# A change to a kernel

A Trainium2 kernel in raw Bass. Each change is traced through the code before it is run; then its result is given, and at the end why.

## The inputs

From the reference program:

~~~python
D_MODEL = 2048
BATCH = 1
SEQ = 512
DEPTH = 1
CTX_LEN = 256
GRID_W = 64
N_DIR = 2
D_MIX = D_MODEL
SSD_WIDTH = D_MIX // 2
GDN_WIDTH = D_MIX - SSD_WIDTH
SSD_HEAD_DIM = 64
SSD_HEADS = SSD_WIDTH // SSD_HEAD_DIM
SSD_GROUPS = 2
SSD_HEADS_PER_GROUP = SSD_HEADS // SSD_GROUPS
SSD_STATE = 128
SSD_CONV_DIM = SSD_WIDTH + 2 * SSD_GROUPS * SSD_STATE
GDN_HEAD_DIM = 128
GDN_HEADS = GDN_WIDTH // GDN_HEAD_DIM
GDN_CONV_DIM = 3 * GDN_WIDTH
CONV_K = 5
CHUNK = 128
EPS = 1e-6
OFF_XBC = D_MIX
OFF_DT = OFF_XBC + SSD_CONV_DIM
OFF_QKV = OFF_DT + N_DIR * SSD_HEADS
OFF_BETA = OFF_QKV + GDN_CONV_DIM
OFF_ALPHA = OFF_BETA + N_DIR * GDN_HEADS
IN_DIM = OFF_ALPHA + N_DIR * GDN_HEADS
DEPTH_2 = 2
N_MEM = 256
W_MEM = D_MODEL // 4
W_CONV = (D_MODEL - W_MEM) // 2
W_DIFF = D_MODEL - W_MEM - W_CONV
W_MIX = W_CONV + W_DIFF + W_MEM
CONV_GROUP_DIM = 128
CONV_GROUPS = W_CONV // CONV_GROUP_DIM
CONV_WIDTH = 3
DIFF_V_DIM = 128
DIFF_HALF_DIM = 64
MEM_HEAD_DIM = 128
def setup_inputs(seed=0):
    out = dict(first_inputs(seed))
    for name, value in second_inputs(seed + 1).items():
        if name != "x":
            out[name + "_2"] = value
    return out
def setup_inputs(seed=0):
    import zlib
    import numpy as np
    out = dict(_drawn_inputs(seed))
    spreads = {}
    factors = {'c_ctx': 3.634,
     'b_ada': 3.205,
     'conv_ssd_b': 5.177,
     'ssd_d': 3.224,
     'ssd_norm_w': 2.763,
     'gdn_norm_w': 4.775,
     'conv_b_2': 6.095,
     'diff_q_norm_g_2': 7.679,
     'diff_k_norm_g_2': 8.0,
     'lambda_k2_2': 5.373,
     'diff_head_norm_g_2': 7.5,
     'mem_norm_g_2': 8.0,
     'mem_q_norm_g_2': 8.0,
     'mem_k_norm_g_2': 8.0}
    for name, (base, spread) in spreads.items():
        noise = np.random.default_rng([zlib.crc32(name.encode()), seed]).standard_normal(out[name].shape)
        drawn = base * np.exp(spread * noise) if base else spread * noise
        out[name] = jnp.asarray(drawn.astype(out[name].dtype))
    for name, factor in factors.items():
        out[name] = (out[name] * factor).astype(out[name].dtype)
    return out
~~~

## The kernel

This version passes the check below. Parts that the changes do not touch are left out, as marked.

~~~python
import numpy as np
import concourse.bass as bass
from concourse import mybir
from contextlib import ExitStack
F32 = mybir.dt.float32
F32R = mybir.dt.float32r
BF16 = mybir.dt.bfloat16
ACT = mybir.ActivationFunctionType
ALU = mybir.AluOpType
AX = mybir.AxisListType
P = 128
D = 2048
KT = D // P
LAT, CTX = 512, 256
TOK = LAT + CTX
EPS = 1e-6
# ... lines 17 to 35 left out
DH, MH = W_DIFF // P, W_MEM // P
# ... lines 37 to 106 left out
def modulate(nc, dr, cols, ident, x_sb, rs):
# ... lines 108 to 112 left out
    with Phase(nc, "ada") as ph:
        st = Stream(ph, banks=False, uk=KT // 4, deep=4, slots=4)
# ... lines 115 to 126 left out
        squared, var_ready, root_ready, diag_ready, rs_done = (ph.sem(n) for n in ("squared", "var_ready", "root_ready", "diag_ready", "rs_done"))
        c_loaded, rows_loaded, x_loaded = ph.sem("c_loaded"), ph.sem("rows_loaded"), [ph.sem(f"x_loaded{j}") for j in range(2)]
# ... lines 129 to 153 left out
        with nc.Block() as block:
# ... lines 155 to 164 left out
            def _(pool):
                def load(n):
                    src, t = tiles[n]
                    pool.dma_start(xin[:, n % 2, :], src[0, t * P:(t + 1) * P, :]).then_inc(x_loaded[n % 2], 16)
# ... lines 169 to 180 left out
                for n in range(2, len(tiles)):
                    pool.wait_ge(x_turned, 4 * (n - 1))
                    pool.wait_ge(squared, n - 1)
# ... lines 184 to 191 left out
            def _(pe):
# ... lines 193 to 195 left out
                def turn_rows(b, s):
                    pe.wait_ge(row_ready, b + 1)
                    pe.sem_inc(passed, 1)
# ... lines 199 to 201 left out
                def body(b0, j, n, dst):
                    pe.wait_ge(x_loaded[j], (n - j) * 8 + 16)
# ... lines 204 to 209 left out
                    for q in range(BT):
# ... lines 211 to 213 left out
                        for u in range(st.U):
# ... lines 215 to 220 left out
                            mm.then_inc(st.unit_done, 1)
# ... lines 222 to 236 left out
            def _(act):
# ... lines 238 to 243 left out
                def body(b0, j, n, dst):
                    for q in range(BT):
                        first = q == 0 and type(b0) is int and b0 == 0
                        st.split_hi(act, b0 + q, (b0 + (q + 1)) * 16, first=first)
                        if q == 0:
# ... lines 249 to 252 left out
                            act.activation(square[:], xin[:, j, :], ACT.Square, accum_out=root[:, bass.ds(n, 1)]).then_inc(squared, 1)
# ... lines 254 to 257 left out
            def _(dve):
# ... lines 259 to 270 left out
                def take(b, s):
                    dve.wait_ge(st.unit_done, b * st.U + st.U)
# ... lines 273 to 287 left out
                dve.wait_ge(squared, NTL)
                dve.tensor_scalar(root[:], root[:], 1.0 / D, EPS, ALU.mult, ALU.add).then_inc(var_ready, 1)
# ... lines 290 to 306 left out
class Stream:
    def __init__(self, ph, ctx=True, banks=True, uk=KT // 2, deep=2, slots=2):
# ... lines 309 to 314 left out
        self.unit_done, self.bank_free = ph.sem("unit_done"), ph.sem("bank_free")
        self.lat = [[ph.pb(f"lat{s}{m}") for m in range(2)] for s in range(2)] if banks else None
        self.ctx = [ph.pb(f"ctx{s}") for s in range(2)] if banks and ctx else None
    def load(self, sp, b, pieces, first=False):
# ... lines 319 to 325 left out
    def split_hi(self, act, b, loaded, n=256, first=False, pieces=1, units=None):
        for j in units or range(self.U):
            act.wait_ge(self.w_loaded[j % self.deep], loaded + j // self.deep * (16 * pieces))
            if not first or j >= self.slots:
                act.wait_ge(self.unit_done, b * self.U + (j - self.slots + 1))
# ... lines 331 to 336 left out
    def products(self, pe, b, s, u_hi, u_lo, tiles=2, lat=True, ctx=True, u_ready=None):
        pe.wait_ge(self.bank_free, b + 1)
        for j in range(self.U):
# ... lines 340 to 353 left out
            mm.then_inc(self.unit_done, 1)
class Norm:
    def __init__(self, ph, src, T, outs, x, cols, modulated=False, rs=None):
# ... lines 357 to 360 left out
            self.sq, self.ones, self.rs = ph.sb("sq", [P, 2, T]), ph.sb("ones", [P, P]), ph.sb("rs", [P, T])
        self.sc = ph.sb("sc", [P, sum(len(segs) for _, _, segs in outs), KT])
        self.banks = [(0, LAT if T > LAT else T)] + ([(LAT, CTX)] if T > LAT else [])
        self.pss = None if self.given else [ph.pb(f"pss{i}") for i in range(len(self.banks))]
        self.ones_loaded, self.x_loaded = ph.sem("ones_loaded"), [ph.sem(f"x_loaded{g}") for g in range(4)]
        self.sq_ready, self.sq_used, self.var_ready = ph.sem("sq_ready"), ph.sem("sq_used"), ph.sem("var_ready")
        self.root_ready, self.scaled, self.moved = ph.sem("root_ready"), ph.sem("scaled"), ph.sem("moved")
        self.round_ready, self.scale_ready, self.u_ready = ph.sem("round_ready"), ph.sem("scale_ready"), ph.sem("u_ready")
    def load(self, sp, dr):
        if not self.given:
            sp.dma_start(self.ones[:], dr.consts[:, C_ONES:C_ONES + P]).then_inc(self.ones_loaded, 16)
        for g in range(4 if self.src is not None else 0):
            x_v = self.src.rearrange("(k p) t -> p k t", p=P)
            sp.dma_start(self.x[:, 4 * g:4 * g + 4, :], x_v[:, 4 * g:4 * g + 4, 0:self.T]).then_inc(self.x_loaded[g], 16)
    def on_act(self, act):
        for k in range(0 if self.given else KT):
            if self.src is not None and k % 4 == 0:
                act.wait_ge(self.x_loaded[k // 4], 16)
            if k >= 2:
                act.wait_ge(self.sq_used, k - 1)
            act.activation(self.sq[:, k % 2, :], self.x[:, k, :], ACT.Square).then_inc(self.sq_ready, 1)
# ... lines 382 to 385 left out
        for k in range(KT):
            act.wait_ge(self.scaled, k + 1)
            n = 0
            for i, (u_hi, _, segs) in enumerate(self.outs):
# ... lines 390 to 396 left out
                if segs[0][3] is not None:
                    op.then_inc(self.moved, 1)
                    act.wait_ge(self.moved, k + 1)
# ... lines 400 to 410 left out
    def on_dve(self, dve):
# ... lines 412 to 443 left out
        for k in range(KT):
            if self.given and self.src is not None and k % 4 == 0:
                dve.wait_ge(self.x_loaded[k // 4], 16)
# ... lines 447 to 450 left out
def project(nc, dr, cols, x_sb, rs):
# ... lines 452 to 459 left out
    with Phase(nc, "proj") as ph:
        u_hi, u_lo = ph.sb("u_hi", [P, KT, TOK], F32R), ph.sb("u_lo", [P, KT, TOK], F32R)
        st = Stream(ph, uk=KT // 4)
# ... lines 463 to 473 left out
        with nc.Block() as block:
# ... lines 475 to 483 left out
            def _(pool):
# ... lines 485 to 487 left out
                for n, (nb, _, ctx, _, _, _, out) in enumerate(SEGS):
                    T = TOK if ctx else LAT
                    with pool.Fori(0, nb) as i:
                        for m in range(2):
                            pool.wait_ge(out_ready[m], i + (BASE[n] + 1 - m))
                            pool.dma_start(out[bass.ds(i * 256 + m * P, P), :], obuf[:, m, 0:T]).then_inc(stored[m], 16)
# ... lines 494 to 504 left out
            def _(act):
# ... lines 506 to 508 left out
                def epilogue(n, i, c, following=True):
# ... lines 510 to 514 left out
                    act.wait_ge(st.unit_done, b * st.U + st.U)
                    for m in range(2):
                        if wcol is None:
                            act.activation(obuf[:, m, 0:LAT], st.lat[s][m][:], ACT.Silu).then_inc(out_ready[m], 1)
# ... lines 519 to 539 left out
                act.wait_ge(st.unit_done, st.U)
# ... lines 541 to 554 left out
            def _(dve):
                def taps(n, i, c):
                    nb, _, ctx, wcol, step, bcol, _ = SEGS[n]
                    if wcol is None:
                        dve.wait_ge(out_ready[1], i * 2 + (BASE[n] + c))
                        dve.sem_inc(st.bank_free, 1)
# ... lines 561 to 579 left out
                    dve.drain().then_inc(st.bank_free, 1)
                dve.sem_inc(st.bank_free, 2)
# ... lines 582 to 586 left out
                dve.sem_inc(st.bank_free, 1)
# ... lines 588 to 602 left out
def decays(nc, dr, tq, ident):
    with Phase(nc, "dec") as ph:
# ... lines 605 to 619 left out
        with nc.Block() as block:
# ... lines 621 to 633 left out
            def _(dve):
# ... lines 635 to 637 left out
                dve.tensor_scalar(xs[:], raw[:], bias[:, 0:1], None, ALU.add).then_inc(d_done, 1)
# ... lines 639 to 720 left out
def ssd(nc, dr, cols, tq, ident):
    XT, NT = SSD_W // P, XBC // P
    GW = SSD_W // SSD_G
    HG = SSD_H // SSD_G
    with Phase(nc, "ssd") as ph:
# ... lines 726 to 737 left out
        zT, sq = ph.sb("zT", [P, XT, LAT]), ph.sb("sq", [P, 2, LAT])
# ... lines 739 to 747 left out
        e_ready, m_ready, diag_done, y_ready = ph.sem("e_ready"), ph.sem("m_ready"), ph.sem("diag_done"), ph.sem("y_ready")
        out_turned, gated, squared, summed = ph.sem("out_turned"), ph.sem("gated"), ph.sem("squared"), ph.sem("summed")
# ... lines 750 to 756 left out
        with nc.Block() as block:
# ... lines 758 to 779 left out
            def _(pool):
# ... lines 781 to 787 left out
                for t, d, g in steps:
# ... lines 789 to 797 left out
                    if c < LCH:
# ... lines 799 to 801 left out
                        pool.tensor_tensor(at, at, tmp[:, ny % 2, :], ALU.add).then_inc(y_added, 1)
# ... lines 803 to 810 left out
            def sum_squares(pe, k):
                pe.wait_ge(squared, k + 1)
                g, n = k // 4, k % 4
                pe.matmul(pb[g][:], ones[:], sq[:, k % 2, :], start=(n == 0), stop=(n == 3)).then_inc(summed, 1)
            @block.tensor
            def _(pe):
# ... lines 817 to 848 left out
                for g in range(SSD_G):
                    with pe.Fori(0, HG // 2) as i:
                        for j in range(2):
                            n = i * 2 + (g * HG + j)
                            pe.wait_ge(m_ready, n + (EB + 1))
                            pe.wait_ge(y_ready, n + 1)
# ... lines 855 to 860 left out
                pe.wait_ge(y_ready, SSD_H + 2)
# ... lines 862 to 871 left out
            def _(act):
# ... lines 873 to 892 left out
                for k in range(XT):
                    act.wait_ge(gated, k + 1)
                    if k >= 2:
                        act.wait_ge(summed, k - 1)
                    act.activation(sq[:, k % 2, :], zT[:, k, :], ACT.Square).then_inc(squared, 1)
# ... lines 898 to 900 left out
            def _(dve):
                dve.sem_inc(m_ready, EB)
# ... lines 903 to 909 left out
                for t, d, g in steps:
# ... lines 911 to 920 left out
                    if t < NCH - 1:
# ... lines 922 to 925 left out
                        else:
# ... lines 927 to 929 left out
                            dve.tensor_tensor(hs, hs, tb[2 + ns % 2][:], ALU.add).then_inc(h_ready, 1)
                        ns += 1
                dve.sem_inc(y_ready, 2)
                dve.wait_ge(cb_taken, 2)
                dve.wait_ge(y_added, len(lat_steps))
                def add_head(i, j, g, n):
                    dve.wait_ge(diag_done, n + 1)
                    at = y[:, :, bass.ds(i * EB * SSD_P + (g * HG + j) * SSD_P, SSD_P)]
                    dve.tensor_tensor(at, at, pb[2 + j % 2][:, 0:LCH * SSD_P].rearrange("p (c e) -> p c e", c=LCH), ALU.add)\
                        .then_inc(y_ready, 1)
                for g in range(SSD_G):
                    with dve.Fori(0, HG // EB) as i:
                        for j in range(EB):
                            n = i * EB + (g * HG + j)
                            dve.wait_ge(e_ready, n + 1)
                            dve.wait_ge(y_ready, n + 1)
# ... lines 946 to 958 left out
                dve.wait_ge(summed, XT)
# ... lines 960 to 968 left out
def gdn(nc, dr, cols, tq, ident):
# ... lines 970 to 972 left out
    with Phase(nc, "gdn") as ph:
        qT, kT, vT = ph.sb("qT", [P, HG, LAT]), ph.sb("kT", [P, HG, TOK]), ph.sb("vT", [P, HG, TOK])
        zT = ph.sb("zT", [P, HG, LAT])
        sq = ph.sb("sq", [P, 2, TOK])
# ... lines 977 to 996 left out
        squared, summed, logged, inverted, unit = (ph.sem(n) for n in ("squared", "summed", "logged", "inverted", "unit"))
# ... lines 998 to 1021 left out
        with nc.Block() as block:
            @block.sync
            def _(sp):
# ... lines 1025 to 1030 left out
                def load(i):
                    for dst, src, sem in ((qT, dr.qT, q_loaded), (kT, dr.kvT, k_loaded)):
                        sp.dma_start(dst[:], src[bass.ds(i * GW, GW), :].rearrange("(k p) t -> p k t", p=P)).then_inc(sem, 16)
                    for d in range(2):
                        sp.dma_start(E[:, d].rearrange("p h c q -> p (h c q)"),
                                     dr.arow[bass.ds(i * HG + (ALPHA0 + d * GDN_H), HG), :].rearrange("a t -> (a t)").partition_broadcast(P))\
                            .then_inc(e_loaded[d], 16)
                    sp.dma_start(vT[:], dr.kvT[bass.ds(i * GW + GDN_W, GW), :].rearrange("(k p) t -> p k t", p=P)).then_inc(v_loaded, 16)
                def load_gate(i):
                    sp.dma_start(zT[:], dr.zT[bass.ds(i * GW + SSD_W, GW), :].rearrange("(k p) t -> p k t", p=P)).then_inc(z_loaded, 16)
                def store(i):
                    for h in range(HG):
                        sp.wait_ge(out_ready, i * HG + (h + 1))
                        sp.dma_start(dr.yT[bass.ds(i * GW + (SSD_W + h * P), P), :], zT[:, h, :]).then_inc(stored, 16)
# ... lines 1045 to 1055 left out
            def _(pool):
                pool.wait_ge(c_loaded, 64)
                pool.tensor_copy(idb[:], bc(ident[:], HG, 1)).then_inc(idb_ready, 1)
                with pool.Fori(0, GDN_H // HG) as i:
                    pool.wait_ge(taken_d, i * (NG // 2) + NG // 2)
                    pool.wait_ge(taken_a, i * (NG // 2) + NG // 2)
                    for t in range(NCH):
# ... lines 1063 to 1071 left out
                        for d in range(2):
# ... lines 1073 to 1079 left out
                            pool.tensor_tensor(tt, tt, bc(ident[:], HG, 1), ALU.add)\
# ... lines 1081 to 1089 left out
            def _(pe):
                pe.wait_ge(c_loaded, 64)
                pe.wait_ge(idb_ready, 1)
                with pe.Fori(0, GDN_H // HG) as i:
                    def w(sem, per, n):
                        pe.wait_ge(sem, i * per + n)
                    for n in range(NT):
                        w(squared, NT, n + 1)
# ... lines 1098 to 1100 left out
                        mm = pe.matmul(Pm[n % 2][:], ones[:], sq[:, n % 2, 0:LAT], start=True, stop=True)
                        if wd > LAT:
                            mm = pe.matmul(Tp[n % 2][:, 0:CTX], ones[:], sq[:, n % 2, LAT:TOK], start=True, stop=True)
                        mm.then_inc(summed, 1)
# ... lines 1105 to 1154 left out
                    def scan(t, part):
                        for d in range(2):
                            c = SCAN[d][t]
                            at, lat = slice(c * P, (c + 1) * P), c < LCH
# ... lines 1159 to 1163 left out
                            if part == 2 and lat:
                                w(r_ready[d], NCH, t + 1)
                                heads_product(X[d], lambda h: qT[:, h, at], S[:, d, :], qs_done[d])
                            if part == 3:
                                w(r_ready[d], NCH, t + 1)
                                w(tt_ready[d], NCH * LV, (t + 1) * LV)
                                if lat:
                                    w(oq_done[d], LCH, lat_before[t] + 1)
                                heads_product(X[d], lambda h: TT[:, d, t % 2, h * P:(h + 1) * P], r[:, d, :], y_done[d])
                            if part == 4 and t < NCH - 1:
                                w(vp_ready[d], NCH - 1, t + 1)
                                if lat:
                                    w(vn_ready[d], LCH, lat_before[t] + 1)
                                heads_product(X[d], lambda h: k_tok[:, c, h * P:(h + 1) * P], vp[:, d, :], ds_done[d])
                            if part == 5 and lat:
# ... lines 1179 to 1202 left out
            def _(act):
                act.wait_ge(eps_ready, 1)
                with act.Fori(0, GDN_H // HG) as i:
                    act.wait_ge(q_loaded, i * 16 + 16)
                    def log_of(n):
                        act.wait_ge(summed, i * NT + (n + 1))
# ... lines 1209 to 1213 left out
                    for n in range(NT):
# ... lines 1215 to 1217 left out
                        if n >= 2:
                            act.wait_ge(summed, i * NT + (n - 1))
                        act.activation(sq[:, n % 2, 0:wd], x[:, h, :], ACT.Square).then_inc(squared, 1)
# ... lines 1221 to 1239 left out
                    act.activation(kq[:], o[:], ACT.Square).then_inc(osq_ready, 1)
# ... lines 1241 to 1243 left out
            def _(dve):
                dve.memset(eps[:, 0:1], EPS * P)
                dve.memset(eps[:, 1:2], EPS)
                dve.drain().then_inc(eps_ready, 1)
                dve.wait_ge(c_loaded, 64)
                with dve.Fori(0, GDN_H // HG) as i:
                    def w(sem, per, n):
                        dve.wait_ge(sem, i * per + n)
                    def col(q, c, d, h, first, n=1):
                        return tq[:, q, c, bass.ds(i * HG + (first + d * GDN_H + h), n)]
                    for d in range(2):
                        w(e_loaded[d], 16, 16)
                        for h in range(HG):
                            for c in range(NCH):
                                op = dve.scalar_tensor_tensor(out=E[:, d, h, c, :], in0=E[:, d, h, c, :], scalar=col(Q_NA, c, d, h, ALPHA0),
                                                              in1=neg[:, d, :], op0=ALU.add, op1=ALU.add)
# ... lines 1260 to 1268 left out
                    def scan(t, part):
                        for d in range(2):
                            c = SCAN[d][t]
                            lat = c < LCH
                            tiles = [(h, slice(h * P, (h + 1) * P)) for h in range(HG)]
                            if part == 1:
                                if t:
                                    w(ks_done[d], NCH - 1, t)
                                    for h, at in tiles:
                                        op = dve.scalar_tensor_tensor(out=r[:, d, at], in0=X[d][:, at], scalar=col(Q_NEA, c, d, h, ALPHA0),
                                                                      in1=v_tok[:, c, at], op0=ALU.mult, op1=ALU.add)
# ... lines 1280 to 1282 left out
                            if part == 2 and lat:
# ... lines 1284 to 1287 left out
                                for h, at in tiles:
                                    op = dve.scalar_tensor_tensor(out=o[:, c, at], in0=X[d][:, at], scalar=col(Q_EA, c, d, h, ALPHA0),
                                                                  in1=o[:, c, at], op0=ALU.mult, op1=ALU.add)
                                op.then_inc(oq_done[d], 1)
                            if part == 3:
# ... lines 1293 to 1296 left out
                                if lat:
                                    dve.tensor_tensor(per_head(vn[:, d, :]), per_head(X[d][:]),
                                                      bc(col(Q_BETA, c, d, 0, BETA0, HG), P, 2), ALU.mult).then_inc(vn_ready[d], 1)
                            if part == 4 and t < NCH - 1:
# ... lines 1301 to 1303 left out
                                else:
                                    for h, at in tiles:
                                        op = dve.scalar_tensor_tensor(out=S[:, d, at], in0=S[:, d, at], scalar=col(Q_ETOT, c, d, h, ALPHA0),
                                                                      in1=X[d][:, at], op0=ALU.mult, op1=ALU.add)
                                op.then_inc(s_ready[d], 1)
                            if part == 5 and lat:
                                dve.drain()
                                w(av_done[d], LCH, lat_before[t] + 1)
                                dve.tensor_tensor(o[:, c, :], o[:, c, :], X[d][:], ALU.add).then_inc(o_done[d], 1)
# ... lines 1313 to 1341 left out
                    dve.tensor_reduce(var[:], kq[:].rearrange("p c (h e) -> p (c h) e", h=HG), AX.X, ALU.add)
                    dve.drain()
                    dve.tensor_scalar(var[:], var[:], 1.0 / P, EPS, ALU.mult, ALU.add).then_inc(var_ready, 1)
# ... lines 1345 to 1357 left out
def project_plain(nc, dr, name, src, T, parts, pairs, cols, x=None, rs=None):
    with Phase(nc, name) as ph:
        st = Stream(ph, ctx=T < LAT)
        u = [(ph.sb(f"u_hi{n}", [P, KT, T], F32R), ph.sb(f"u_lo{n}", [P, KT, T], F32R)) for n in range(len(parts))]
        norm = Norm(ph, src, T, [(hi, lo, [(0, T, scale, None)]) for (hi, lo), (_, scale, _) in zip(u, parts)],
                    ph.sb("x", [P, KT, T]) if x is None else x, cols, rs=rs)
# ... lines 1364 to 1368 left out
        def bank(s, m):
            return st.lat[s][m][:] if T == LAT else st.ctx[s][:, m * CTX:(m + 1) * CTX]
        with nc.Block() as block:
            @block.sync
            def _(sp):
                norm.load(sp, dr)
                for n, (part, turns, ca, cb, _, _) in enumerate(pairs):
# ... lines 1376 to 1379 left out
                    with sp.Fori(1 if n == 0 else 0, turns) as i:
                        for c, col in enumerate((ca, cb)):
                            st.load(sp, i * 2 + (BASE[n] + c), [(0, w_v[:, :, bass.ds(i * 256 + col, 256)])])
            @block.gpsimd
            def _(pool):
                for n, (part, turns, ca, cb, _, _) in enumerate(pairs):
                    out = parts[part][2]
                    with pool.Fori(0, turns) as i:
                        for c, col in enumerate((ca, cb)):
                            pool.wait_ge(out_ready, i * 4 + (2 * BASE[n] + 2 * c + 2))
                            pool.dma_start(out[bass.ds(i * 256 + col, 256), :].rearrange("(m p) t -> p m t", p=P),
# ... lines 1391 to 1394 left out
            def _(pe):
                norm.on_pe(pe)
                for c in range(2):
                    st.products(pe, c, c, *u[0], lat=T == LAT, ctx=T < LAT, u_ready=None if c else norm.u_ready)
                for n, (part, turns, *_) in enumerate(pairs):
                    with pe.Fori(0 if n else 1, turns) as i:
                        for c in range(2):
                            st.products(pe, i * 2 + (BASE[n] + c), c, *u[part], lat=T == LAT, ctx=T < LAT)
            @block.scalar
            def _(act):
                def epilogue(n, i, c):
                    func = pairs[n][4 + c]
                    act.wait_ge(st.unit_done, i * 4 + (2 * BASE[n] + 2 * c + 2))
# ... lines 1408 to 1419 left out
                        i = pairs[n][1] - 1
                        st.split_hi(act, i * 2 + BASE[n] + 1, i * 32 + 16 * (BASE[n] + 2))
                        epilogue(n, i, 0)
                        epilogue(n, i, 1)
            @block.vector
            def _(dve):
                def free(n, i, c):
                    dve.wait_ge(out_ready, i * 4 + (2 * BASE[n] + 2 * c + 2))
                    dve.sem_inc(st.bank_free, 1)
                dve.sem_inc(st.bank_free, 2)
                st.split_lo(dve, 0)
                norm.on_dve(dve)
                for n in range(len(pairs)):
                    last = n == len(pairs) - 1
                    with dve.Fori(0, pairs[n][1] - last) as i:
                        for c in range(2):
                            st.split_lo(dve, i * 2 + (BASE[n] + c + 1))
                            free(n, i, c)
                    if last:
                        i = pairs[n][1] - 1
                        st.split_lo(dve, i * 2 + BASE[n] + 1)
                        free(n, i, 0)
def project_out(nc, dr, name, w_v, src_x, dst_x, cols, post, x, x_rs):
    NB = D // 256
# ... lines 1444 to 1449 stand in the diff
        pss = ph.pb("pss")
        y_loaded, x_loaded, c_loaded = [ph.sem(f"y_loaded{g}") for g in range(4)], ph.sem("x_loaded"), ph.sem("c_loaded")
        y_hi_ready, y_ready, zero_ready = ph.sem("y_hi_ready"), ph.sem("y_ready"), ph.sem("zero_ready")
        moved, squared, summed = ph.sem("moved"), ph.sem("squared"), ph.sem("summed")
        var_ready, std_ready, rs_ready, scaled = ph.sem("var_ready"), ph.sem("std_ready"), ph.sem("rs_ready"), ph.sem("scaled")
        added, stored = ph.sem("added"), ph.sem("stored")
        x_squared, x_summed, x_var_ready, x_root_ready = (ph.sem(n) for n in ("x_squared", "x_summed", "x_var_ready", "x_root_ready"))
        px = ph.pb("px")
        y_v, x_v = (a.rearrange("(k p) t -> p k t", p=P) for a in (dr.yT, src_x))
        with nc.Block() as block:
            @block.sync
            def _(sp):
                st.load(sp, 0, [(0, w_v[:, :, 0:256])], first=True)
# ... lines 1463 to 1472 stand in the diff
                for g in range(4):
                    sp.wait_ge(added, 4 * g + 4)
                    sp.dma_start(o_v[:, 4 * g:4 * g + 4, :], x[:, 4 * g:4 * g + 4, :]).then_inc(stored, 16)
                sp.wait_ge(stored, 64)
            @block.gpsimd
            def _(pool):
                if post:
                    pool.wait_ge(rs_ready, 1)
                    for k in range(0, KT, 2):
                        pool.tensor_tensor(res[:, k, :], res[:, k, :], rs[:], ALU.mult).then_inc(scaled, 1)
# ... lines 1483 to 1489 stand in the diff
                def add_squares(i):
                    for n in range(4):
                        pe.wait_ge(squared, i * 4 + (n + 1))
# ... lines 1493 to 1520 stand in the diff
                        act.wait_ge(y_loaded[k // 4], 16)
                    act.activation(y_hi[:, k, :], x[:, k, :], ACT.Copy).then_inc(y_hi_ready, 1)
                with act.Fori(0, NB // 2 - 1) as i:
                    for c in range(2):
                        st.split_hi(act, i * 2 + (c + 1), i * 32 + 16 * (c + 2))
                        epilogue(i, c)
                i = NB // 2 - 1
                st.split_hi(act, i * 2 + 1, i * 32 + 32)
                epilogue(i, 0)
                epilogue(i, 1)
# ... lines 1531 to 1556 stand in the diff
                        free(i, c)
# ... lines 1558 to 1565 stand in the diff
                    dve.wait_ge(summed, KT + 2)
                    dve.tensor_scalar(rs[:], pss[:], 1.0 / D, EPS, ALU.mult, ALU.add).then_inc(var_ready, 1)
                    dve.wait_ge(std_ready, 1)
                    dve.reciprocal(rs[:], rs[:]).then_inc(rs_ready, 1)
                    dve.drain()
                    for k in range(KT):
                        if k % 2 == 0:
                            dve.tensor_tensor(res[:, k + 1, :], res[:, k + 1, :], rs[:], ALU.mult)
                            dve.wait_ge(scaled, k // 2 + 1)
                        else:
                            dve.drain()
# ... lines 1577 to 1588 stand in the diff
    with Phase(nc, "fin") as ph:
        o = ph.sb("o", [P, LCH, D])
        bank = [ph.pb(f"bank{i}") for i in range(4)]
        turned, taken_d, taken_a, stored = (ph.sem(n) for n in ("turned", "taken_d", "taken_a", "stored"))
        order = [(g, t) for g in range(4) for t in range(LCH)]
        with nc.Block() as block:
            @block.sync
            def _(sp):
                for g in range(4):
                    sp.wait_ge(taken_d, 2 * g + 2)
                    sp.wait_ge(taken_a, 2 * g + 2)
                    sp.dma_start(dr.out[0].rearrange("(t p) n -> p t n", p=P)[:, :, g * 512:(g + 1) * 512],
                                 o[:, :, g * 512:(g + 1) * 512]).then_inc(stored, 16)
                sp.wait_ge(stored, 64)
            @block.tensor
            def _(pe):
                for q, (g, t) in enumerate(order):
                    if q >= 4:
                        pe.wait_ge(taken_a if q % 2 else taken_d, (q - 4) // 2 + 1)
                    for k in range(4):
                        mm = pe.transpose(bank[q % 4][:, k * P:(k + 1) * P], x[:, 4 * g + k, t * P:(t + 1) * P], ident[:])
                    mm.then_inc(turned, 1)
            @block.vector
            def _(dve):
# ... lines 1613 to 1622 left out
def mix(nc, dr, l, cols, ident):
# ... lines 1624 to 1631 left out
    with Phase(nc, f"mix{l}") as ph:
# ... lines 1633 to 1635 left out
        sq = ph.sb("sq", [P, 2, LAT])
# ... lines 1637 to 1644 left out
        sums, rc = ph.sb("sums", [P, 8 * (DH + MH)]), ph.sb("rc", [P, 8])
# ... lines 1646 to 1658 left out
        eps_ready, summed, logged, inverted = (ph.sem(n) for n in ("eps_ready", "summed", "logged", "inverted"))
        squared = [ph.sem(f"squared{j}") for j in range(2)]
# ... lines 1661 to 1685 left out
        with nc.Block() as block:
            @block.sync
            def _(sp):
# ... lines 1689 to 1706 left out
                with sp.Fori(1, DH // 2) as i:
                    for j in range(2):
                        sp.wait_ge(qk_ready, i * 2 + j)
                        sp.dma_start(alibi[:, j, :], dr.alibi[:, bass.ds(i * (2 * ABIAS) + j * ABIAS, ABIAS)]).then_inc(alibi_loaded[j], 16)
# ... lines 1711 to 1718 left out
            def _(pool):
                for n in range(0, NN, 2):
# ... lines 1721 to 1725 left out
                    if n:
                        pool.wait_ge(summed, n - 1)
                    pool.tensor_tensor(sq[:, 0, 0:wd], x, x, ALU.mult).then_inc(squared[0], 1)
# ... lines 1729 to 1741 left out
            def _(pe):
                pe.sem_inc(pv_done, 2)
                pe.wait_ge(c_loaded, 16 * 6)
                for n in range(NN):
                    _, wd, mat, _ = norm_tile(n)
                    pe.wait_ge(squared[n % 2], n // 2 + 1)
                    if n >= 2:
                        pe.wait_ge(logged, n - 1)
                    pe.matmul(nb[n % 2][:, 0:wd], mat[:], sq[:, n % 2, 0:wd], start=True, stop=True).then_inc(summed, 1)
# ... lines 1751 to 1768 left out
                def weigh(i, s):
# ... lines 1770 to 1778 left out
                    def times_v(b):
                        u = 4 * s + b
                        pe.wait_ge(pt_ready[b % 2], i * 8 + (u // 2 + 2))
                        for k in range(LCH):
                            mm = pe.matmul(ob[c][:, b * P:(b + 1) * P], PT[:, b % 2, k, :],
                                           v_tok[:, k, bass.ds(i * 2 * P + j * P, P)], start=(k == 0), stop=(k == LCH - 1))
# ... lines 1785 to 1804 left out
                pe.sem_inc(mtr, 2)
# ... lines 1806 to 1814 left out
                def mem_weigh(i, j, following):
# ... lines 1816 to 1826 left out
                    for g in range(2):
                        pe.wait_ge(mpt, i * 4 + (2 * j + g + 3))
                        for b in range(2):
                            for k in range(MT):
                                mm = pe.matmul(ob[0][:, (2 * g + b) * P:(2 * g + b + 1) * P], PT[:, g, b * MT + k, :],
                                               mv_tok[:, k, bass.ds(i * 2 * P + j * P, P)], start=(k == 0), stop=(k == MT - 1))
# ... lines 1833 to 1849 left out
            def _(act):
                act.wait_ge(eps_ready, 1)
                def log_of(n):
                    _, wd, _, (scale, e) = norm_tile(n)
                    act.wait_ge(summed, n + 1)
                    act.activation(inv[:, n, 0:wd], nb[n % 2][:, 0:wd], ACT.Ln, bias=eps[:, e:e + 1], scale=scale).then_inc(logged, 1)
                for n in range(1, NN, 2):
# ... lines 1857 to 1861 left out
                    if n >= 2:
                        act.wait_ge(summed, n - 1)
                    act.activation(sq[:, 1, 0:wd], x, ACT.Square).then_inc(squared[1], 1)
# ... lines 1865 to 1878 left out
                def exps(i, s, blocks):
# ... lines 1880 to 1882 left out
                    for b in blocks:
                        act.activation(sc[:, 4 * c + b, :], sc[:, 4 * c + b, :], ACT.Exp, bias=nmx[:, 4 * c + b:4 * c + b + 1],
                                       accum_out=sums[:, bass.ds(i * 16 + (4 * s + b), 1)]).then_inc(exp_done, 1)
# ... lines 1886 to 1895 left out
                act.sem_inc(pt_ready[0], 1)
# ... lines 1897 to 1903 left out
                act.sem_inc(mexp, 2)
                act.wait_ge(var_ready, 1)
                act.activation(var[:], var[:], ACT.Sqrt).then_inc(std_ready, 1)
                with act.Fori(0, MH // 2) as i:
                    for j in range(2):
                        for g in range(2):
                            act.wait_ge(mtr, i * 4 + (2 * j + g + 1))
                            act.wait_ge(mmax, i * 4 + (2 * j + g + 1))
                            for b in range(2):
                                op = act.activation(sc[:, 2 * g + b, 0:MEMTOK], sb[g][:, b * MEMTOK:(b + 1) * MEMTOK], ACT.Exp,
                                                    bias=nmx[:, 2 * g + b:2 * g + b + 1],
                                                    accum_out=sums[:, bass.ds(i * 8 + (8 * DH + 4 * j + 2 * g + b), 1)])
                            op.then_inc(mexp, 1)
            @block.vector
            def _(dve):
                for e, v in enumerate((DIFF_HALF * EPS, EPS, P * EPS)):
# ... lines 1920 to 1925 left out
                dve.tensor_reduce(lam[:, 0:2], lamp[:], AX.X, ALU.add).then_inc(lam_sum, 1)
                h0 = COL["diff_head_norm_g_2"] + l
                dve.tensor_scalar(gain[:], cols[:, h0:h0 + 1], 1.0 - lam_init, None, ALU.mult)
                for k in range(CT):
# ... lines 1930 to 1938 left out
                    dve.tensor_scalar(cz[:, j, :], cv[:, j, 0, :], cols[:, w0 + CT:w0 + CT + 1], cols[:, b0:b0 + 1], ALU.mult, ALU.add)
                    for wc, (a, z, off) in ((w0, (1, LAT, -1)), (w0 + 2 * CT, (0, LAT - 1, 1))):
                        dve.drain()
                        dve.scalar_tensor_tensor(out=cz[:, j, a:z], in0=cv[:, j, 0, a + off:z + off], scalar=cols[:, wc:wc + 1],
                                                 in1=cz[:, j, a:z], op0=ALU.mult, op1=ALU.add)
# ... lines 1944 to 1952 left out
                dve.tensor_scalar(lam[:, 2:3], lam[:, 2:3], -lam_init, None, ALU.add)
# ... lines 1954 to 1959 left out
                def head(i, j):
                    unit(dyn(qk, bass.ds(i * 2 + j, 1)), qs[:, j, :], COL["diff_q_norm_g_2"] + l, dyn(inv, bass.ds(i * 2 + j, 1)))
                    unit(dyn(qk, bass.ds(i * 2 + (DH + j), 1)), ks[:, j, :], COL["diff_k_norm_g_2"] + l,
                         dyn(inv, bass.ds(i * 2 + (DH + j), 1)))
                def maxima(i, s, first=False):
# ... lines 1965 to 1972 left out
                    for b in range(LCH):
                        dve.wait_ge(score_done, i * 16 + (4 * s + b + 1))
                        dve.sem_inc(passed, 1)
                        dve.tensor_tensor_reduce(out=sc[:, 4 * c + b, :], in0=sb[b % 2][:],
                                                 in1=alibi[:, j, (LCH - 1 - b) * P:(LCH - 1 - b) * P + LAT],
                                                 scale=1.0, scalar=-3.0e38, op0=ALU.add, op1=ALU.max,
# ... lines 1979 to 1989 left out
                def combine(i, j):
                    dve.wait_ge(exp_done, i * 16 + (8 * j + 8))
                    dve.reciprocal(rc[:], sums[:, bass.ds(i * 16 + 8 * j, 8)])
# ... lines 1993 to 1996 left out
                    at = dyn(o, bass.ds(i * 2 + j, 1))
# ... lines 1998 to 2000 left out
                    dve.tensor_tensor(at, at, otmp[:], ALU.add).then_inc(comb_done, 1)
                for sem in (read_done, pt_ready[1], comb_done, mcomb):
                    dve.sem_inc(sem, 1)
# ... lines 2004 to 2020 left out
                dve.sem_inc(mpt, 2)
                def mem_units(i, j):
                    unit(dyn(mq, bass.ds(i * 2 + j, 1)), qs[:, j, :], COL["mem_q_norm_g_2"] + l, dyn(inv, bass.ds(i * 2 + (NQK + j), 1)))
                    unit(dyn(mk, bass.ds(i * 2 + j, 1), MEMTOK), ks[:, j, :], COL["mem_k_norm_g_2"] + l,
                         dyn(inv, bass.ds(i * 2 + (NQK + MH + j), 1), MEMTOK), MEMTOK)
# ... lines 2026 to 2032 left out
                def mem_head(i, j, following):
# ... lines 2034 to 2041 left out
                    dve.reciprocal(rc[:, 0:4], sums[:, bass.ds(i * 8 + (8 * DH + 4 * j), 4)])
                    dve.drain()
                    dve.wait_ge(mpv, i * 4 + (2 * j + 2))
                    at = dyn(o, bass.ds(i * 2 + (DH + j), 1))
# ... lines 2046 to 2052 left out
                dve.tensor_scalar(var[:], var[:], 1.0 / P, EPS, ALU.mult, ALU.add).then_inc(var_ready, 1)
# ... lines 2054 to 2077 left out
def program(nc, dr):
    with Phase(nc, "all") as whole:
# ... lines 2080 to 2097 left out
        for l in range(LAYERS + 1):
            with Phase(nc, f"x{l}") as ph:
                x, x_rs = ph.sb("x", [P, KT, LAT]), ph.sb("x_rs", [P, LAT])
# ... lines 2101 to 2135 left out
~~~

## The check

Each version is built for the chip and then run in the instruction-level simulator with its race detector on. The run must end, and the outputs must be finite and agree with the reference within bounds. A version can fail by a data race, a semaphore race, a deadlock, NaN or inf, wrong values, a read of memory that it has not written, or a refusal by the build. The simulator fills memory that was never written with NaN and refuses most reads of bytes that still belong to an earlier tile. The race detector takes semaphore waits and drains, with what follows from them, as order. Queue order serves between TensorE's matmuls and transposes, except in the row-tile case below; on another engine it does not order a compute instruction's write after an earlier compute instruction's read, whatever the distance. It also counts as data races, when nothing orders them, two engines on one PSUM bank and 32-partition quadrant, reads included; two matmuls from different row tiles of one tiling mode into one bank and quadrant; and two Pool instructions in which different Q7 cores both read or both write the same 16 partitions, the cores being counted from each operand's start partition. A wait on an engine's compute instruction covers its earlier compute instructions. Most reads of SBUF or PSUM bytes last written under another tensor's name are refused, padding included.

## Change 1, to the kernel above

~~~diff
--- before.py
+++ after.py
@@ -1444,6 +1444,7 @@
     with Phase(nc, name) as ph:
         st = Stream(ph, ctx=False)
         y_hi, y_lo = ph.sb("y_hi", [P, KT, LAT], F32R), ph.sb("y_lo", [P, KT, LAT], F32R)
+        sums = post or dst_x is not None
         res = ph.sb("res", [P, KT, LAT])
         sq = ph.sb("sq", [P, 2, LAT])
         rs, ones, gate = ph.sb("rs", [P, LAT]), ph.sb("ones", [P, P]), ph.sb("gate", [P, KT])
@@ -1463,10 +1464,13 @@
                 sp.dma_start(ones[:], dr.consts[:, C_ONES:C_ONES + P]).then_inc(c_loaded, 16)
                 for g in range(4):
                     sp.dma_start(x[:, 4 * g:4 * g + 4, :], y_v[:, 4 * g:4 * g + 4, :]).then_inc(y_loaded[g], 16)
+                if not post:
+                    sp.dma_start(res[:], x_v[:, :, 0:LAT]).then_inc(x_loaded, 16)
                 with sp.Fori(1, NB) as i:
                     st.load(sp, i, [(0, w_v[:, :, bass.ds(i * 256, 256)])])
-                sp.wait_ge(y_ready, KT)
-                sp.dma_start(x[:], x_v[:, :, 0:LAT]).then_inc(x_loaded, 16)
+                if post:
+                    sp.wait_ge(y_ready, KT)
+                    sp.dma_start(x[:], x_v[:, :, 0:LAT]).then_inc(x_loaded, 16)
                 if dst_x is None:
                     return
                 o_v = dst_x.rearrange("(k p) t -> p k t", p=P)
@@ -1483,7 +1487,7 @@
             @block.tensor
             def _(pe):
                 pe.wait_ge(c_loaded, 16)
-                if post:
+                if sums:
                     pe.sem_inc(summed, 2)
                     pe.wait_ge(zero_ready, 1)
                     pe.matmul(pss[:], ones[:], rs[:], start=True, stop=False, skip_group_check=True)
@@ -1493,28 +1497,35 @@
                         pe.matmul(pss[:], ones[:], sq[:, n % 2, :], start=False, stop=False, skip_group_check=True).then_inc(summed, 1)
                 for c in range(2):
                     st.products(pe, c, c, y_hi, y_lo, ctx=False, u_ready=None if c else y_ready)
-                if post:
+                if sums:
                     add_squares(0)
                 with pe.Fori(1, NB // 2) as i:
                     for c in range(2):
                         st.products(pe, i * 2 + c, c, y_hi, y_lo, ctx=False)
-                    if post:
+                    if sums:
                         add_squares(i)
-                if dst_x is not None:
+                if post:
                     for k in range(KT):
                         pe.wait_ge(x_squared, k + 1)
                         pe.matmul(px[:], ones[:], sq[:, k % 2, :], start=(k == 0), stop=(k == KT - 1)).then_inc(x_summed, 1)
             @block.scalar
             def _(act):
                 def epilogue(i, c):
+                    if not post:
+                        if sums:
+                            for m in range(2):
+                                act.wait_ge(summed, i * 4 + (2 * c + m + 1))
+                                act.wait_ge(added, i * 4 + (2 * c + m + 1))
+                                at = x[:, bass.ds(i * 4 + (2 * c + m), 1), :].rearrange("p a t -> p (a t)")
+                                act.activation(sq[:, m, :], at, ACT.Square).then_inc(squared, 1)
+                        return
                     act.wait_ge(st.unit_done, i * 4 + (2 * c + 2))
                     for m in range(2):
                         at = res[:, bass.ds(i * 4 + (2 * c + m), 1), :].rearrange("p a t -> p (a t)")
                         act.activation(at, st.lat[c][m][:], ACT.Copy).then_inc(moved, 1)
-                    if post:
-                        for m in range(2):
-                            act.wait_ge(summed, i * 4 + (2 * c + m + 1))
-                            act.activation(sq[:, m, :], st.lat[c][m][:], ACT.Square).then_inc(squared, 1)
+                    for m in range(2):
+                        act.wait_ge(summed, i * 4 + (2 * c + m + 1))
+                        act.activation(sq[:, m, :], st.lat[c][m][:], ACT.Square).then_inc(squared, 1)
                 st.split_hi(act, 0, 16, first=True)
                 for k in range(KT):
                     if k % 4 == 0:
@@ -1531,26 +1542,37 @@
                 if post:
                     act.wait_ge(var_ready, 1)
                     act.activation(rs[:], rs[:], ACT.Sqrt).then_inc(std_ready, 1)
-                if dst_x is not None:
+                if post:
                     for k in range(KT):
                         act.wait_ge(added, k + 1)
                         if k >= 2:
                             act.wait_ge(x_summed, k - 1)
                         act.activation(sq[:, k % 2, :], x[:, k, :], ACT.Square).then_inc(x_squared, 1)
+                if dst_x is not None:
                     act.wait_ge(x_var_ready, 1)
                     act.activation(x_rs[:], x_rs[:], ACT.Sqrt).then_inc(x_root_ready, 1)
             @block.vector
             def _(dve):
                 def free(i, c):
-                    dve.wait_ge(squared if post else moved, i * 4 + (2 * c + 2))
-                    dve.sem_inc(st.bank_free, 1)
+                    if post:
+                        dve.wait_ge(squared, i * 4 + (2 * c + 2))
+                        dve.sem_inc(st.bank_free, 1)
+                        return
+                    dve.wait_ge(st.unit_done, i * 4 + (2 * c + 2))
+                    for m in range(2):
+                        at = bass.ds(i * 4 + (2 * c + m), 1)
+                        dve.tensor_tensor(x[:, at, :].rearrange("p a t -> p (a t)"), st.lat[c][m][:],
+                                          res[:, at, :].rearrange("p a t -> p (a t)"), ALU.add).then_inc(added, 1)
+                    dve.drain().then_inc(st.bank_free, 1)
                 dve.sem_inc(st.bank_free, 2)
-                if post:
+                if sums:
                     dve.memset(rs[:], 0.0).then_inc(zero_ready, 1)
                 st.split_lo(dve, 0)
                 for k in range(KT):
                     dve.wait_ge(y_hi_ready, k + 1)
                     dve.tensor_tensor(y_lo[:, k, :], x[:, k, :], y_hi[:, k, :].bitcast(F32), ALU.subtract).then_inc(y_ready, 1)
+                if not post:
+                    dve.wait_ge(x_loaded, 16)
                 with dve.Fori(0, NB // 2 - 1) as i:
                     for c in range(2):
                         st.split_lo(dve, i * 2 + (c + 1))
@@ -1558,8 +1580,8 @@
                 i = NB // 2 - 1
                 st.split_lo(dve, i * 2 + 1)
                 free(i, 0)
-                dve.wait_ge(x_loaded, 16)
                 if post:
+                    dve.wait_ge(x_loaded, 16)
                     g0 = COL["mod"] + 2 * KT
                     dve.tensor_tensor(gate[:], cols[:, g0:g0 + KT], cols[:, COL["post_norm_w"]:COL["post_norm_w"] + KT], ALU.mult)
                     dve.wait_ge(moved, KT)
@@ -1577,12 +1599,13 @@
                         dve.scalar_tensor_tensor(out=x[:, k, :], in0=res[:, k, :], scalar=gate[:, k:k + 1], in1=x[:, k, :],
                                                  op0=ALU.mult, op1=ALU.add).then_inc(added, 1)
                 else:
-                    dve.wait_ge(moved, KT)
-                    for k in range(KT):
-                        dve.tensor_tensor(x[:, k, :], x[:, k, :], res[:, k, :], ALU.add).then_inc(added, 1)
+                    free(i, 1)
                 if dst_x is not None:
-                    dve.wait_ge(x_summed, KT)
-                    dve.tensor_scalar(x_rs[:], px[:], 1.0 / D, EPS, ALU.mult, ALU.add).then_inc(x_var_ready, 1)
+                    if post:
+                        dve.wait_ge(x_summed, KT)
+                    else:
+                        dve.wait_ge(summed, KT + 2)
+                    dve.tensor_scalar(x_rs[:], (px if post else pss)[:], 1.0 / D, EPS, ALU.mult, ALU.add).then_inc(x_var_ready, 1)
                     dve.wait_ge(x_root_ready, 1)
                     dve.reciprocal(x_rs[:], x_rs[:])
 def finish(nc, dr, x, ident):
~~~

### Trace

1. Hunks in order.
- `sums = post or dst_x is not None`: a Python flag; no memory.
- sync: with `not post`, `res` is loaded from `x_v` before the weight loop (`x_loaded` +16). The late load into `x`, behind `y_ready`, stays only for `post`.
- tensor: the zero matmul into `pss`, `sem_inc(summed, 2)` and `add_squares` now run under `sums`. The `px` matmuls run under `post`.
- scalar: in the `not post` epilogue the bank copies into `res` are gone. With `sums`, ACT squares `x` tiles into `sq`, waiting `summed` and `added`. The late squares run under `post`; the root of `x_rs` still runs under `dst_x is not None`.
- vector: `free` without `post` waits `unit_done`, writes `x = bank + res` for two tiles (`added` +1 each), then drains into `bank_free`. The memset of `rs` is under `sums`, and `x_loaded` is waited before the loop. The final `moved` wait and adds are replaced by `free(i, 1)`. `x_rs` comes from `pss` after `summed >= KT + 2`.

2. Counts. NB = 8 and KT = 16. `Stream(ph, ctx=False)` has uk = 8, so U = 2. Block b = 2i + c finishes at `unit_done` = 2b + 2 = 4i + 2c + 2, which is what `free` waits. For b = 0 that is 2, for b = 3 it is 8, for b = 7 it is 16. Each `free` handles tiles 4i + 2c + m: 0 and 1 first, 6 and 7 at b = 3, 14 and 15 last. The loop covers i = 0..2, then `free(3, 0)` and `free(3, 1)`. `added` ends at 16, and each tile is written once.

3. Is `res` written before its first read? With `not post`, the single DMA fills all 16 tiles with 512 columns, and `dve.wait_ge(x_loaded, 16)` stands before the first `free`. The DMA page of the Trainium skill says the full 16 means all data landed. No ACT copy writes `res` on this path now, so the load has no rival. In the `post` path the DMA still targets `x`, and DVE still waits before using it.

4. Can DVE overwrite `x` while y is being read from it? ACT reads x[:, k] for `y_hi`, and DVE waits `y_hi_ready` up to 16 before leaving the y_lo loop, so ACT's reads are ordered. DVE's own subtract reads x[:, k] too, and queue order gives nothing for a later write. `free(0, 0)` waits `unit_done >= 2`. PE's block 0 is called with `u_ready=y_ready`, and y_ready is incremented by those subtracts. Its second unit consumes k = 8..15, so its completion follows the last subtract. The lines of `products` holding the wait itself are left out, but the argument is passed for just that purpose, and PE cannot correctly read y_lo without it. The y DMAs into `x` precede ACT's copies through `y_loaded`. This closes.

5. PSUM banks. DVE is the only reader of `st.lat` on the new path. Reads of lat[c] start after `unit_done` 4i+2c+2, when PE's last matmul of that block is complete. PE's next write to the pair is block b + 2, behind `bank_free >= b + 3`. The count starts at 2, and block b's `dve.drain().then_inc(st.bank_free, 1)` makes it b + 3. The drain waits for both adds. While DVE reads pair c, PE may be in pair 1 - c or in `pss`, which are other banks. Each add has one PSUM and one SBUF input with an F32 SBUF output, which is legal. Increments come from DVE alone, in its order.

6. Deadlock trial, `sums` without `post`. ACT: split_hi(0), y_hi, split_hi(1), epilogue(0,0). The last waits `added` 1 and 2, produced by free(0,0). DVE reaches that after split_lo(1), whose input split_hi(1) was issued before the epilogue. free(0,0) needs only block 0.
 ACT then does split_hi(2), waiting `unit_done` 3 and 4, both from block 1, which needs nothing later than split(1). DVE does split_lo(2), free(0,1), so `added` reaches 4.
 In epilogue(0,1), m = 0 waits `summed >= 3`. PE, after block 1, enters add_squares(0) with `squared` already at 2, so it raises summed to 3 and 4. ACT's tiles 2 and 3 pass, then PE's n = 2 and 3. Block 2 follows with `bank_free >= 3` met.

7. Middle and end. At i = 1, c = 1, the square of tile 7 waits summed >= 8. The tile 5 matmul gives 2 + 6 = 8, and its `squared` is 6, already given. At i = 3: split_hi(7) waits unit_done 13 and 14, supplied by block 6. Then epilogue(3,0) waits added 13 and 14 from free(3,0), and epilogue(3,1) waits 15 and 16 from the new free(3,1). No wait points to its own successor.

8. Is `sq` overwritten too early? The square of tile n waits summed >= n + 1, meaning n - 1 matmuls done beyond the initial 2, so tile n - 2's matmul on the same half is complete. PE reads half n % 2 after `squared >= n + 1`. This closes, and the read of x[:, n] is behind `added >= n + 1`; nothing writes x[:, n] afterwards.

9. `pss`: DVE zeroes `rs` and signals `zero_ready`; PE waits it and `c_loaded`. The PSUM page says the start matmul clears the bits across its bank and quadrants and overwrites, so adding zeros makes a valid seed. Sixteen accumulations follow, and other banks' starts do not touch it. The final `summed` is 18 = KT + 2, exactly DVE's wait, so DVE reads after PE's last write. The value is the sum of squares of the final x, each tile once, so `x_rs` is correct. ACT's Sqrt follows `x_var_ready` and the reciprocal follows `x_root_ready`.

10. Removed waits. ACT's epilogue wait on `unit_done` is gone; does `split_hi` lose protection? It has its own: block b, unit j waits 2b + j - 1, which is exactly the completion of unit j in block b - 1. `moved` has no waiter left without `post`. The sync wait on `y_ready` guarded only the load into `x`, which is now absent.

11. Stores wait `added` 4g + 4 before reading four tiles. If source and destination were the same DRAM tensor, the `res` load finished before any add. If `dst_x` is None and `post` is false, ACT only splits, PE only multiplies, and DVE finishes with a drain after free(3,1); `sums` is false everywhere together, so no wait is orphaned. With `post`, instructions match the old ones when `dst_x` is given; without it the extra squares are matched by `px` matmuls.

12. Weighing. No buffer or bank is added, and slices such as `x[:, bass.ds(...), :]` follow the form already used for `res`. The riskiest new access is DVE's in-place write of `x` over y, closed by `dve.wait_ge(st.unit_done, ...)` through `y_ready`, together with `y_hi_ready`. The remaining doubt lies in the unprinted lines of `products` and `split_lo`. The forecast is that the version passes.

Verdict before the run: it passes the check (chance of passing: 89 in 100).

### Result

The version passed the check.

## Why change 1 passed

A near version deadlocked:

~~~text
DeadlockException: Deadlock detected!
simulate(): machine quiescent with 48 timeline(s) still parked — deadlock:
  core 0 I-12821: parked on SemWait { wait: SyncWait { sync_type: semaphore, id: 120, ant_name: Some("out0_rs_ready"), wait_mode: sem_ge_imm, wait_value: Some(1), wait_reg: None }, receive_overhead_ns: 35 }
  core 0 I-12952: parked on SemWait { wait: SyncWait { sync_type: semaphore, id: 103, ant_name: Some("out0_lo_ready"), wait_mode: sem_ge_imm, wait_value: Some(3), wait_reg: None }, receive_overhead_ns: 29 }
[cut]
~~~

From that version to this one:

~~~diff
--- before.py
+++ after.py
@@ -1572,5 +1572,6 @@
                     dve.wait_ge(y_hi_ready, k + 1)
                     dve.tensor_tensor(y_lo[:, k, :], x[:, k, :], y_hi[:, k, :].bitcast(F32), ALU.subtract).then_inc(y_ready, 1)
-                dve.wait_ge(x_loaded, 16)
+                if not post:
+                    dve.wait_ge(x_loaded, 16)
                 with dve.Fori(0, NB // 2 - 1) as i:
                     for c in range(2):
@@ -1581,4 +1582,5 @@
                 free(i, 0)
                 if post:
+                    dve.wait_ge(x_loaded, 16)
                     g0 = COL["mod"] + 2 * KT
                     dve.tensor_tensor(gate[:], cols[:, g0:g0 + KT], cols[:, COL["post_norm_w"]:COL["post_norm_w"] + KT], ALU.mult)
~~~

The easiest place to break was the position of `dve.wait_ge(x_loaded, 16)`. The two paths load at different points on the sync queue. Without `post`, `res` is loaded before `with sp.Fori(1, NB) as i:`, so DVE may wait before its block loop. With `post`, the load into `x` is issued only after all weight loads and `sp.wait_ge(y_ready, KT)`.

This version guards the early wait with `if not post:` and keeps the `post` wait after `free(i, 0)`, as in the kernel before the change.

The near version waited unconditionally before the loop. Its message names `out0_lo_ready` parked at 3. With two units per block, that is the first unit of block 1, which `split_lo` would supply inside the loop DVE had not entered. The parked waiter is likely PE. The weight loads behind it likely stall on reused slots (the body of `load` is left out), so sync never issues the load that raises `x_loaded`, and the cycle closes. `out0_rs_ready` at 1 matches `pool.wait_ge(rs_ready, 1)`, which exists only with `post` and follows from DVE being stuck.

The rule comes from the code and the message: a wait must not stand ahead of work that the awaited DMA's queue needs first. On the non-`post` path, no wait on `added`, `squared`, `summed` or `bank_free` needs the products of a block later than the ones whose tiles or banks it guards: ACT's wait on `added`, for instance, is met by the `free` of the same block.

The trace in hindsight. The forecast was right. Steps 6 and 7 carry the non-`post` wait order, and step 11 carries the `post` path with "instructions match the old ones". Step 3 only says that "DVE still waits before using it". No step asks whether the wait's position could block the weight loads that precede the `x` load on sync, which is the risk the near version met. Step 11 is false in "ACT only splits": ACT also runs the 16 `y_hi` copies. The other counts hold on recount. Step 4 rests on the left-out wait inside `products`, and steps 6 and 12 lean on unprinted `split_lo` lines; the pass settles those doubts for the checker only. It shows nothing about the chip.

To carry over. When a DMA is moved on one branch only, trace its consumer's wait on each branch against everything queued before that DMA, including weight loads that need the consumer's own engine to make progress.
